# A change to a kernel

A Trainium2 kernel in raw Bass. Each change is traced through the code before it is run; then its result is given, and at the end why.

## The inputs

From the reference program:

~~~python
D_MODEL = 1024
BATCH = 1
SEQ = 1024
DEPTH = 1
N_MIXERS = 4
EPS = 1e-6
SB_HEADS = 16
SB_HEAD_DIM = D_MODEL // SB_HEADS
SB_WIDTH = SB_HEADS * SB_HEAD_DIM
SB_BLOCK = 128
HG_HEAD_DIM = 128
HG_WIDTH = D_MODEL
HG_HEADS = HG_WIDTH // HG_HEAD_DIM
HG_CHUNK = 64
M2_WIDTH = 2 * D_MODEL
M2_HEAD_DIM = 64
M2_HEADS = M2_WIDTH // M2_HEAD_DIM
M2_GROUPS = 8
M2_STATE = 128
M2_CONV = 4
M2_CHUNK = 128
M2_CONV_DIM = M2_WIDTH + 2 * M2_GROUPS * M2_STATE
M2_IN = M2_WIDTH + M2_CONV_DIM + M2_HEADS
RET_HEADS = 4
RET_QK_DIM = D_MODEL // RET_HEADS
RET_V_WIDTH = 2 * D_MODEL
RET_V_DIM = RET_V_WIDTH // RET_HEADS
RET_CHUNK = 128
RET_ROT_BASE = 10000.0
RET_IN = 2 * D_MODEL + 2 * RET_V_WIDTH
kernel_name = "hybrid_interleaved_sb_hgrn2_ssd_retention"
F32 = jnp.float32
_drawn_inputs = setup_inputs
def setup_inputs(seed: int = 0) -> dict:
    key = jax.random.key(seed)
    ks = jax.random.split(key, 24)
    nA, nB, nC, nD = (_layers_of(m) for m in range(N_MIXERS))
    def w(k, shape, fan_in):
        return jax.random.normal(k, shape, F32) * (fan_in ** -0.5)
    def gain(k, shape):
        return 1.0 + 0.02 * jax.random.normal(k, shape, F32)
    dt0 = jnp.exp(jax.random.uniform(ks[12], (nC, M2_HEADS), F32, math.log(1e-3), math.log(1e-1)))
    return {
        "x": jax.random.normal(ks[0], (BATCH, SEQ, D_MODEL), F32),
        "norm_g": gain(ks[1], (DEPTH, D_MODEL)),
        "sb_w_in": w(ks[2], (nA, D_MODEL, 4 * SB_WIDTH), D_MODEL),
        "sb_w_out": w(ks[3], (nA, SB_WIDTH, D_MODEL), SB_WIDTH),
        "hg_w_in": w(ks[4], (nB, D_MODEL, 4 * HG_WIDTH), D_MODEL),
        "hg_lb_logits": 0.5 * jax.random.normal(ks[5], (DEPTH, HG_WIDTH), F32),
        "hg_norm_g": gain(ks[6], (nB, HG_WIDTH)),
        "hg_w_out": w(ks[7], (nB, HG_WIDTH, D_MODEL), HG_WIDTH),
        "m2_w_in": w(ks[8], (nC, D_MODEL, M2_IN), D_MODEL),
        "m2_conv_w": w(ks[9], (nC, M2_CONV, M2_CONV_DIM), M2_CONV),
        "m2_conv_b": 0.02 * jax.random.normal(ks[10], (nC, M2_CONV_DIM), F32),
        "m2_dt_bias": dt0 + jnp.log(-jnp.expm1(-dt0)),
        "m2_a_log": jnp.log(jax.random.uniform(ks[13], (nC, M2_HEADS), F32, 1.0, 16.0)),
        "m2_d": gain(ks[14], (nC, M2_HEADS)),
        "m2_norm_g": gain(ks[15], (nC, M2_WIDTH)),
        "m2_w_out": w(ks[16], (nC, M2_WIDTH, D_MODEL), M2_WIDTH),
        "ret_w_in": w(ks[17], (nD, D_MODEL, RET_IN), D_MODEL),
        "ret_w_out": w(ks[18], (nD, RET_V_WIDTH, D_MODEL), RET_V_WIDTH),
        "final_g": gain(ks[19], (D_MODEL,)),
    }
def setup_inputs(seed=0):
    import zlib
    import numpy as np
    out = dict(_drawn_inputs(seed))
    spreads = {}
    factors = {'norm_g': 4.656, 'final_g': 2.838}
    for name, (base, spread) in spreads.items():
        noise = np.random.default_rng([zlib.crc32(name.encode()), seed]).standard_normal(out[name].shape)
        drawn = base * np.exp(spread * noise) if base else spread * noise
        out[name] = __import__('jax').numpy.asarray(drawn.astype(out[name].dtype))
    for name, factor in factors.items():
        out[name] = (out[name] * factor).astype(out[name].dtype)
    return out
~~~

## The kernel

This version passes the check below. Parts that the changes do not touch are left out, as marked.

~~~python
from contextlib import ExitStack
import concourse.bass as bass
from concourse import mybir
ALU = mybir.AluOpType
ACT = mybir.ActivationFunctionType
F32 = mybir.dt.float32
F32R = mybir.dt.float32r
U8 = mybir.dt.uint8
P = 128
D = 1024
S = 1024
HEADS = 16
HD = D // HEADS
PAIRS = HEADS // 2
KB = D // P
HALF = 512
GQ = HALF // P
SLOTS = 16
EPS = 1e-6
SCALE = HD ** -0.5
UNITS0 = 3
T_PER_PAIR, AV_PER_PAIR = 26, 24
# ... lines 23 to 36 left out
STEADY, LAST = plan(True), plan(False)
FIRST_SKIPS = 8
# ... lines 39 to 42 left out
def av_base(p):
    return AV_PER_PAIR * p - FIRST_SKIPS
def is_last(p):
    return isinstance(p, int) and p == PAIRS - 1
def is_tail(p):
    return isinstance(p, int) and p == PAIRS
def is_first(p):
    return isinstance(p, int) and p == 0
def wait(eng, sem, value):
    if not isinstance(value, int) or value > 0:
        eng.wait_ge(sem, value)
# ... lines 54 to 80 left out
def gate_at(p, s):
    evac = evac_at(p, s)
    if not evac or evac[0] != "g":
        return None
    return evac[1], 2 * p - 1 if s == 0 else 2 * p + evac[1]
PROLOGUE = (("k", 0), ("v", 0), ("q", 0), ("k", 1), ("v", 1), ("q", 1))
ROOTS = 3
X_ACT, X_DVE = (3, 6, 7), (0, 1, 2, 4, 5)
X_SCALED = [(1, X_ACT.index(b) + 1) if b in X_ACT else (0, X_DVE.index(b) + 1) for b in range(KB)]
WARM_UP = 40
X_UNITS = [(b, 0, 2) for b in range(KB)] + [(b, 2, 2) for b in range(KB)] + [(b, GQ, GQ) for b in range(KB)]
UNITS_X = len(X_UNITS)
BANKS = 5
PARTIAL_TILES = 2
ORDER = [*range(PARTIAL_TILES, KB), *range(PARTIAL_TILES), *range(KB, 2 * KB)]
EARLY = [(n, b) for n in [*range(PARTIAL_TILES), *ORDER[:BANKS]] for b in range(PAIRS - 1)]
EARLY_BY_SLOT = {(PAIRS - 1, s): n for s, n in zip(range(8, 16), (2, 2, 2, 1, 4, 3, 3, 3))}
EARLY_BY_SLOT |= {(PAIRS, s): 4 for s in range(5)}
X_COUNT = [sum(ORDER[m] >= PARTIAL_TILES for m in range(at % 4, at + 1, 4)) for at in range(2 * KB)]
PARTIAL_SLOTS = (11, 13)
WO_RING = 4
WO_BY_SLOT = {5: (0,), 6: (1,), 7: (2,), 8: (3,), 9: (4, 5), 10: (6,), 12: (7,)}
WO_BY_TILE = {0: (0, 1), 1: (2,), 2: (3,), 3: (4,), 4: (5,), 5: (6, 7)}
def z_offset(i):
    return 2 * P if P * (i + 1) == HALF + P else 0
def stick_breaking_layer(nc, x, norm_g, w_in, w_out, final_g, out):
    o_hi_dram = nc.dram_tensor("o_hi_scratch", [PAIRS, P, S], F32).ap()
    o_lo_dram = nc.dram_tensor("o_lo_scratch", [PAIRS, P, S], F32).ap()
    with ExitStack() as ctx:
        def sb(name, shape, dt=F32):
            return ctx.enter_context(nc.sbuf_tensor(name, shape, dt))
        def ps(name, shape, dt=F32):
            return ctx.enter_context(nc.psum_tensor(name, shape, dt))
        def sem(name):
            return ctx.enter_context(nc.semaphore(name))
        hT = sb("hT", [P, 2, KB, S], F32R)
        arena = sb("arena", [P, 2, 4, 2 * S], F32R)
        w_raw = sb("w_raw", [P, 2, HALF])
        a_g = [sb("a_group0", [P, GQ, HALF]), sb("a_group1", [P, GQ, S])]
        rest = sb("rest", [P, 2, S + 1])
        aT = sb("aT", [P, 2, 2, HALF], F32R)
        aT_pad = sb("aT_pad", [P, 2, 2 * P], F32R)
        stage = sb("stage", [P, 2, HALF])
        gate = sb("gate", [P, S])
        oT = sb("oT", [P, S])
        o_split = sb("o_split", [P, 2, HALF], F32R)
        ident = sb("ident", [P, P])
        restart = sb("restart", [P, S], U8)
        g_col = sb("g_col", [P, KB])
        ssq = sb("ssq", [P, 2 * KB])
        rstd = sb("rstd", [P, KB])
        mean_sq = sb("mean_sq", [P, KB])
        newton = sb("newton", [P, KB])
        eps_col = sb("eps_col", [P, 1])
        with nc.sbuf_tensor("w_split", [P, 2, 2, KB, P], F32R) as w_split:
            pass
        wo_raw = sb("wo_raw", [P, WO_RING, HALF])
        x_blocks = ([a_g[1][:, b, :] for b in range(4)]
                    + [a_g[0][:, 2 * b:2 * b + 2, :].rearrange("p a n -> p (a n)") for b in range(2)]
                    + [rest[:, b, 0:S] for b in range(2)])
        wq_split = arena[:, 1, 3, :].rearrange("p (l b n) -> p l b n", l=2, b=KB)
        def first_w(n):
            unit, part = n // 2, n % 2
            to = wq_split if unit == 2 else w_split[:, unit % 2]
            return to[:, 0, 4 * part:4 * part + 4, :], to[:, 1, 4 * part:4 * part + 4, :]
        def x_unit(u):
            b, first, count = X_UNITS[u]
            return b, slice(first * P, (first + count) * P), z_banks[u % 4][:, 0:count * P]
        def q_of(par, hh):
            return arena[:, par, 0, hh * S:(hh + 1) * S]
        def k_of(par, hh, swapped):
            return arena[:, par, 2 if swapped else 1, hh * S:(hh + 1) * S]
        def v_of(par):
            return arena[:, par, 3, :].rearrange("p (b x d) -> p b x d", b=KB, x=4)
        def w_out_of(half, hl):
            return arena[:, half, 2 * hl:2 * hl + 2, :].rearrange("p a (b n) -> p (a b) n", n=HALF)
        z_ps = [ps(f"z_ps{b}", [P, S]) for b in range(2)]
        t_ps = [ps(f"t_ps{b}", [P, HALF]) for b in range(2)]
        proj_ps = ps("proj_ps", [P, HALF])
# ... lines 160 to 166 left out
        x_squared = sem("x_squared")
# ... lines 168 to 170 left out
        x_scaled = sem("x_scaled")
        x_scaled_act = sem("x_scaled_act")
        xt_done = sem("xt_done")
        xt_hi = sem("xt_hi")
        xt_lo = sem("xt_lo")
        w_loaded = [sem(f"w_loaded{b}") for b in range(2)]
        w_hi = sem("w_hi")
        w_ready = sem("w_ready")
        proj_done = sem("proj_done")
        stage_ready = sem("stage_ready")
        qk_hi = sem("qk_hi")
        qk_split = sem("qk_split")
        gate_sig = sem("gate_sig")
        gate_ready = sem("gate_ready")
        k_swapped = sem("k_swapped")
        z_ready = sem("z_ready")
# ... lines 187 to 193 left out
        av_done = sem("av_done")
# ... lines 195 to 199 left out
        o_stored = sem("o_stored")
        o_loaded = [[sem(f"o_loaded{half}_{b}") for b in range(PAIRS - 1)] for half in range(2)]
        wo_loaded = [sem(f"wo_loaded{b}") for b in range(WO_RING)]
        wo_hi = sem("wo_hi")
        wo_ready = sem("wo_ready")
        xs_loaded = [sem(f"xs_loaded{n}") for n in range(PARTIAL_TILES)]
# ... lines 206 to 219 left out
        x_squared_dve = sem("x_squared_dve")
        block = ctx.enter_context(nc.Block())
        def wait_wo(eng, n):
            eng.wait_ge(wo_loaded[n % WO_RING], 16 * (n // WO_RING + 1))
            eng.wait_ge(av_done, AV_PER_PAIR * (PAIRS - 1 + n // KB))
        def wo_lo_part(engine, n):
            engine.tensor_tensor(w_out_of(n // KB, 1)[:, n % KB, :], wo_raw[:, n % WO_RING, :],
                                 w_out_of(n // KB, 0)[:, n % KB, :].bitcast(F32), ALU.subtract
                                 ).then_inc(wo_ready, 1)
        y_half = a_g[1][:, :, :].rearrange("p a (b n) -> p (a b) n", b=2)
        def y_of(n):
            return y_half[:, n, :] if n < KB else gate[:, (n % 2) * HALF:(n % 2 + 1) * HALF]
        def out_of(b):
            return [stage[:, 0, :], stage[:, 1, :]] if b % 2 else [oT[:, 0:HALF], oT[:, HALF:S]]
        def split_of(p, half):
            if is_tail(p):
                cols = slice(half * HALF, (half + 1) * HALF)
                return hT[:, 0, PAIRS - 1, cols], hT[:, 1, PAIRS - 1, cols]
            return o_split[:, 0, :], o_split[:, 1, :]
        def load_x_block(eng, b):
            eng.dma_start(x_blocks[b], x[b * P:(b + 1) * P, :]).then_inc(x_loaded[b], 16)
        def over_pairs(eng, slot, last_slot=6):
            for s in range(SLOTS):
                slot(0, 0, s)
            with eng.Fori(0, (PAIRS - 2) // 2) as two:
                for odd in range(2):
                    for s in range(SLOTS):
                        slot(two * 2 + (1 + odd), 1 - odd, s)
            for s in range(SLOTS):
                slot(PAIRS - 1, 1, s)
            for s in range(last_slot + 1):
                slot(PAIRS, 0, s)
        @block.sync
        def _(sp):
            wo_v = w_out.rearrange("(b p) n -> b p n", p=P)
            def load_w(n, half, buf, columns):
                wait(sp, w_ready, n - 1)
                sp.dma_start(w_raw[:, buf, :], w_in[bass.ds(columns, 1), half, :, :]
                             .rearrange("a p n -> (a p) n")).then_inc(w_loaded[buf], 16)
            def swap_k(p, par):
                sp.wait_ge(qk_split, 4 * p + (3 if is_first(p) else 2))
                wait(sp, z_ready, SLOTS * p - SLOTS)
                for hh in range(2):
                    for to in range(2):
                        sp.dma_start(k_of(par, hh, True)[HD * to:HD * to + HD, :].bitcast(F32),
                                     k_of(par, hh, False)[HD * (1 - to):HD * (1 - to) + HD, :].bitcast(F32)
                                     ).then_inc(k_swapped, 16)
            load_x_block(sp, 1)
            kinds = (1, 2, 0)
            for n in range(2 * UNITS0):
                load_w(n, n % 2, n % 2, kinds[n // 2] * KB)
                if n == 1:
                    for b in (3, 5, 7):
                        load_x_block(sp, b)
            for half in range(2):
                load_w(2 * UNITS0 + half, half, half, KB + 1)
            swap_k(0, 0)
            def slot(p, par, s):
                if s % 4 < 2 and not (isinstance(p, int) and p >= PAIRS - 1):
                    m = s // 4
                    columns = p + (2 * KB + 1, 1, 3 * KB, KB + 2)[m]
                    load_w(2 * (UNITS0 + 1 + m) + 8 * p + s % 4, s % 4, s % 4, columns)
                if s in (3, 7) and not is_first(p) and not is_tail(p):
                    half = s // 4
                    sp.wait_ge(o_lo, 2 * p - 1 + half)
                    for dram, hl in ((o_hi_dram, 0), (o_lo_dram, 1)):
                        sp.dma_start(dram[bass.ds(p - 1, 1), :, half * HALF:(half + 1) * HALF]
                                     .rearrange("a p n -> (a p) n"),
                                     o_split[:, hl, :].bitcast(F32)).then_inc(o_stored, 16)
                if s == 5 and not (isinstance(p, int) and p >= PAIRS - 1):
                    swap_k(p + 1, 1 - par)
# ... lines 291 to 296 left out
            for p in (PAIRS - 3, PAIRS - 2):
                for s in range(SLOTS):
# ... lines 299 to 301 left out
                    else:
                        slot(p, p % 2, s)
            def load_wo(n):
                if n == 0:
                    sp.wait_ge(proj_done, 2 * UNITS0 + 8 * (PAIRS - 1))
                wait(sp, wo_ready, n - WO_RING + 1)
                sp.dma_start(wo_raw[:, n % WO_RING, :], wo_v[n % KB, :, (n // KB) * HALF:(n // KB + 1) * HALF]
                             ).then_inc(wo_loaded[n % WO_RING], 16)
            def load_o(half, b):
                cols = slice(half * HALF, (half + 1) * HALF)
                for dram, hl in ((o_hi_dram, 0), (o_lo_dram, 1)):
                    sp.dma_start(hT[:, hl, b, cols].bitcast(F32), dram[b, :, cols]).then_inc(o_loaded[half][b], 16)
            for n in range(WO_RING):
                load_wo(n)
            slot(PAIRS - 1, 1, 3)
            sp.wait_ge(proj_done, 2 * UNITS0 + 8 * (PAIRS - 1) + 1)
            sp.wait_ge(o_stored, 64 * (PAIRS - 2))
            load_o(0, 0)
            load_o(0, 1)
            load_wo(4)
            load_o(0, 2)
            load_wo(5)
            load_o(0, 3)
            slot(PAIRS - 1, 1, 7)
            load_wo(6)
            load_o(0, 4)
            load_o(0, 5)
            load_wo(7)
            sp.wait_ge(o_stored, 64 * (PAIRS - 1))
            load_o(0, PAIRS - 2)
            for n in range(PARTIAL_TILES):
                sp.wait_ge(gate_ready, 2 * PAIRS - 1 + n)
                sp.dma_start(stage[:, n, :], x[n * P:(n + 1) * P, 0:HALF]).then_inc(xs_loaded[n], 16)
            sp.wait_ge(proj_done, 2 * UNITS0 + 8 * (PAIRS - 1) + 2)
            for b in range(PAIRS - 1):
                load_o(1, b)
            def load_x(n):
                wait(sp, y_sum, n - 3)
                if n == 0:
                    sp.wait_ge(t_done, t_base(PAIRS))
                if ORDER[n] < PARTIAL_TILES:
                    return
                b, nh = ORDER[n] % KB, ORDER[n] // KB
                sp.dma_start(a_g[0][:, n % 4, :], x[b * P:(b + 1) * P, nh * HALF:(nh + 1) * HALF]
                             ).then_inc(xr_loaded[n % 4], 16)
            for n in range(KB, KB + WO_RING):
                load_wo(n)
            sp.wait_ge(a_ready, SLOTS * PAIRS)
            sp.dma_start(rest[:, 1, 0:S], final_g.rearrange("(a n) -> a n", a=1).to_broadcast([P, S])
                         ).then_inc(fg_loaded, 16)
# ... lines 352 to 360 left out
        def _(pe):
# ... lines 362 to 374 left out
            def transpose_x(u):
# ... lines 376 to 382 left out
                last.then_inc(xt_done, 1)
            def project_first(unit, bank, cols, b):
                weights = wq_split if unit == 2 else w_split[:, unit]
                for n, (wl, hl) in enumerate(((0, 0), (0, 1), (1, 0))):
                    mm = nc.tensor.matmul(bank, weights[:, wl, b, :], hT[:, hl, b, cols],
                                          start=(b == 0 and n == 0), stop=(b == KB - 1 and n == 2))
                return mm
            pe.wait_ge(consts_ready, 2)
            for n in range(WARM_UP):
                nc.tensor.transpose(z_banks[0][:, 0:P], ident[:, :], ident[:, :])
            for u in range(4):
                transpose_x(u)
            for quarter in range(2):
                for unit, bank in enumerate((proj_ps, o_ps)):
                    cols = slice(quarter * 2 * P, (quarter + 1) * 2 * P)
                    for b in range(KB):
                        pe.wait_ge(xt_lo, KB * quarter + b + 1)
                        pe.wait_ge(w_ready, 2 * unit + b // 4 + 1)
                        mm = project_first(unit, bank[:, cols], cols, b)
                        if quarter == 0 and b // 4 == unit:
# ... lines 403 to 405 left out
                    if quarter == 1:
                        mm.then_inc(proj_done, 1)
            for h, (kind, half) in enumerate(PROLOGUE):
                if h < 2:
# ... lines 410 to 477 left out
            def slot(p, par, s):
                q_late = is_first(p) and s == 0
                if q_late:
                    project_part(p, s)
                    transpose_v(1, 1, 4, 0)
                if not is_tail(p):
                    for block in {0: (s, s + 1), 1: ()}.get(s % 8, (s,)):
                        scores(p, par, block)
                if v_t_at(p, s) is not None:
                    t = v_t_at(p, s)
                    transpose_v(t_base(p) + t, t % 2, 2 * UNITS0 + 8 * p + 2 + (s == 8), int(s == 8))
                if not is_tail(p) and s in proj_slots(p) and not q_late:
                    project_part(p, s)
                if isinstance(p, int):
                    for _ in range(EARLY_BY_SLOT.get((p, s), 0)):
                        project_out(*early.pop(0))
                for t, av, ahh, grp, j in av_at(p, s):
                    apar = 1 - par if s < 5 else par
                    pe.wait_ge(t_lo, t_base(p) + t + 1)
                    if j == 0:
                        group = {1: -1, 5: 0, 9: 1, 13: 2}[s]
                        wait(pe, o_summed, 4 * p + group)
                    rel = max(0, j - GQ * grp)
                    for hl in range(2):
                        if rel == GQ - 1:
                            c, moving = HALF - 2 * P, aT_pad[:, hl, :]
                        else:
                            c = rel * P
                            moving = aT[:, av % 2, hl, c:HALF]
                        mm = nc.tensor.matmul(o_ps[:, c:HALF], v_of(apar)[:, j, 2 * ahh:2 * ahh + 2, :]
                                              .rearrange("p x d -> p (x d)"), moving,
                                              start=(j == 0 and hl == 0),
                                              stop=(j == GQ * (grp + 1) - 1 and hl == 1))
                    mm.then_inc(av_done, 1)
                for t, av, thh, grp, j in units_at(p, s):
                    wait(pe, t_lo, t_base(p) + t - 1)
                    if j == 0:
                        pe.wait_ge(a_ready, SLOTS * p + (0 if s < 4 else 4 * (s // 4)))
                    for i2 in range(max(0, j - GQ * grp), GQ):
                        last = nc.tensor.transpose(t_ps[t % 2][:, i2 * P:(i2 + 1) * P],
                                                   a_g[grp][:, i2, j * P:(j + 1) * P], ident[:, :])
                    last.then_inc(t_done, 1)
# ... lines 520 to 522 left out
            for n in ORDER:
                for b in range(PAIRS - 1 if n in [*ORDER[:BANKS], *range(PARTIAL_TILES)] else 0, KB):
                    mm = project_out(n, b)
                mm.then_inc(y_done, 1)
        @block.scalar
        def _(act):
            for b in range(0, KB, 2):
                load_x_block(act, b)
            act.wait_ge(consts_ready, 2)
            def root(cols, ready, count):
                act.wait_ge(ready, count)
                nc.scalar.activation(rstd[:, cols], ssq[:, cols], ACT.Sqrt, scale=1.0 / D,
                                     bias=eps_col[:, :]).then_inc(root_ready, 1)
            nc.scalar.activation(newton[:, 0:1], eps_col[:, :], ACT.Sqrt).then_inc(table_loaded, 1)
            def square_x(n, b):
                act.wait_ge(x_loaded[b], 16)
                wait(act, x_squared, n)
                nc.scalar.activation(oT[:, :], x_blocks[b], ACT.Square,
                                     accum_out=ssq[:, b:b + 1]).then_inc(x_squared, 1)
            def hi_x(u):
                b, cols, bank = x_unit(u)
                act.wait_ge(xt_done, u + 1)
                nc.scalar.activation(hT[:, 0, b, cols], bank, ACT.Copy, scale=g_col[:, b:b + 1]).then_inc(xt_hi, 1)
            def scale_x(b, number):
                act.wait_ge(rstd_ready, 5 * number)
                nc.scalar.activation(x_blocks[b], x_blocks[b], ACT.Copy, scale=rstd[:, b:b + 1]
                                     ).then_inc(x_scaled_act, 1)
            def hi_first_w(n):
                act.wait_ge(w_loaded[n % 2], 16 * (n // 2 + 1))
                nc.scalar.activation(first_w(n)[0], w_raw[:, n % 2, :].rearrange("p (b n) -> p b n", b=4),
                                     ACT.Copy).then_inc(w_hi, 1)
            square_x(0, 0)
            act.wait_ge(x_squared_dve, 1)
            root(slice(0, 2), x_squared, 1)
            hi_first_w(0)
            hi_first_w(1)
            square_x(1, 2)
            act.wait_ge(g_loaded, 16)
            for u in range(4):
                hi_x(u)
            square_x(2, 3)
            root(slice(2, 4), x_squared, 3)
            for u in range(4, KB):
                hi_x(u)
            scale_x(3, 2)
            for u in range(KB, 2 * KB):
                hi_x(u)
                if u in (KB + 1, KB + 3):
                    square_x(3 + (u - KB) // 2, 4 + u - KB - 1)
            act.wait_ge(x_squared_dve, 3)
            root(slice(4, 8), x_squared, 5)
            scale_x(6, 3)
            scale_x(7, 3)
            def v_hi(par, half, t_index, t_bank):
                act.wait_ge(t_done, t_index + 1)
                nc.scalar.activation(v_of(par)[:, GQ * half:GQ * half + GQ, 0:4:3, :],
                                     t_ps[t_bank][:, :].rearrange("p (b x d) -> p b x d", b=GQ, x=2),
                                     ACT.Copy).then_inc(t_hi, 1)
            def to_stage(bank, h, buf):
                act.wait_ge(proj_done, h + 1)
                nc.scalar.activation(stage[:, buf, :], bank[:, :], ACT.Copy).then_inc(stage_ready, 1)
            for h, (kind, half) in enumerate(PROLOGUE):
                if h in (2, 4, 5):
                    act.wait_ge(qk_split, {2: 1, 4: 2, 5: 3}[h])
                if h == 3:
                    act.wait_ge(t_done, 1)
                to_stage((proj_ps, o_ps)[h % 2], h, h % 2)
                if h == 1:
                    for u in range(2 * KB, UNITS_X):
                        hi_x(u)
                    v_hi(0, 0, 0, 0)
            def heads_hi(kind, par, half):
                cols = slice(half * HALF, (half + 1) * HALF)
                for hh in range(2):
                    rows = slice(HD * hh, HD * hh + HD)
                    to = q_of(par, hh) if kind == "q" else k_of(par, hh, False)
                    last = nc.scalar.activation(to[rows, cols], stage[rows, half, :], ACT.Copy)
                last.then_inc(qk_hi, 1)
            def split_hi_w(ring, part, unit):
                act.wait_ge(proj_done, 2 * unit - 2)
                act.wait_ge(w_loaded[part], 16 * unit + 16)
                nc.scalar.activation(w_split[:, ring, 0, 4 * part:4 * part + 4, :],
                                     w_raw[:, part, :].rearrange("p (b n) -> p b n", b=4), ACT.Copy
                                     ).then_inc(w_hi, 1)
            v_hi(0, 1, 1, 1)
            act.wait_ge(w_hi, 2 * UNITS0 + 2)
            def slot(p, par, s):
                evac = evac_at(p, s)
# ... lines 611 to 658 left out
                width, grp, first = P * (i + 1), i // GQ, z_offset(i)
                act.wait_ge(z_ready, SLOTS * p + s + 1)
                wait(act, a_ready, SLOTS * p + s - 1)
                nc.scalar.activation(rest[:, s % 2, S - width:S], z_ps[s % 2][:, first:first + width], ACT.Sigmoid,
                                     scale=-SCALE).then_inc(rest_ready, 1)
# ... lines 664 to 666 left out
                    t = v_t_at(p, s)
                    v_hi(1 - par, s // 8, t_base(p) + t, t % 2)
                if s % 4 in (1, 2) and not is_last(p):
                    split_hi_w((UNITS0 + 1 + s // 4) % 2, s % 4 - 1, UNITS0 + 4 * p + s // 4 + 1)
                if is_last(p):
                    for n in WO_BY_SLOT.get(s, ()):
                        wait_wo(act, n)
                        nc.scalar.activation(w_out_of(0, 0)[:, n, :], wo_raw[:, n % WO_RING, :], ACT.Copy
                                             ).then_inc(wo_hi, 1)
            over_pairs(act, slot)
            for at, n in enumerate(ORDER):
                act.wait_ge(y_sum, at + 1)
                wait(act, y_squared, at)
# ... lines 680 to 692 left out
                        act.dma_start(out[b * P:(b + 1) * P, HALF:S], out_of(b)[1]).then_inc(stored[b % 2], 16)
            for odd in range(2):
                act.wait_ge(stored[odd], 16 * KB)
        @block.vector
        def _(dve):
            def next_w(n):
                dve.wait_ge(w_loaded[n % 2], 16 * (n // 2 + 1))
                nc.vector.tensor_copy(first_w(n)[0], w_raw[:, n % 2, :].rearrange("p (b n) -> p b n", b=4)
                                      ).then_inc(w_hi, 1)
            def rsqrt_steps(cols, n):
                r, m, t = rstd[:, cols], mean_sq[:, cols], newton[:, cols]
                nc.vector.tensor_scalar(m, ssq[:, cols], 1.0 / D, EPS, ALU.mult, ALU.add).then_inc(mean_ready, 1)
                yield
                dve.wait_ge(root_ready, n + 1)
                nc.vector.reciprocal(r, r).then_inc(rstd_ready, 1)
                yield
                dve.wait_ge(mean_ready, n + 1)
                dve.wait_ge(rstd_ready, 5 * n + 1)
                nc.vector.tensor_tensor(t, r, r, ALU.mult).then_inc(rstd_ready, 1)
                yield
                dve.wait_ge(rstd_ready, 5 * n + 2)
                nc.vector.tensor_tensor(t, t, m, ALU.mult).then_inc(rstd_ready, 1)
                yield
                dve.wait_ge(rstd_ready, 5 * n + 3)
                nc.vector.tensor_scalar(t, t, -0.5, 1.5, ALU.mult, ALU.add).then_inc(rstd_ready, 1)
                yield
                dve.wait_ge(rstd_ready, 5 * n + 4)
                nc.vector.tensor_tensor(r, r, t, ALU.mult).then_inc(rstd_ready, 1)
                dve.wait_ge(rstd_ready, 5 * n + 5)
                yield
            def rsqrt(cols, n):
                for _ in rsqrt_steps(cols, n):
                    pass
# ... lines 726 to 728 left out
            def square_x(n, b):
                dve.wait_ge(x_loaded[b], 16)
                wait(dve, x_squared_dve, n)
                nc.vector.tensor_tensor_reduce(gate[:, :], x_blocks[b], x_blocks[b], 1.0, 0.0, ALU.mult, ALU.add,
                                               ssq[:, b:b + 1]).then_inc(x_squared_dve, 1)
            def scale_x(blocks):
                for b in blocks:
                    nc.vector.tensor_scalar(x_blocks[b], x_blocks[b], rstd[:, b:b + 1], None,
                                            ALU.mult).then_inc(x_scaled, 1)
            def lo_x(u):
                b, cols, bank = x_unit(u)
                dve.wait_ge(xt_hi, u + 1)
                nc.vector.scalar_tensor_tensor(hT[:, 1, b, cols], bank, g_col[:, b:b + 1],
                                               hT[:, 0, b, cols].bitcast(F32), ALU.mult, ALU.subtract
                                               ).then_inc(xt_lo, 1)
            square_x(0, 1)
            dve.wait_ge(table_loaded, 1)
            dve.wait_ge(x_squared_dve, 1)
            dve.wait_ge(x_squared, 1)
            rsqrt(slice(0, 2), 0)
            scale_x(X_DVE[:2])
            dve.wait_ge(g_loaded, 16)
            for u in range(4):
                lo_x(u)
            next_w(2)
            dve.wait_ge(x_squared, 3)
            root_of_second = rsqrt_steps(slice(2, 4), 1)
            for u in range(4, KB):
                next(root_of_second)
                lo_x(u)
                if u == KB - 4:
                    next_w(3)
            for _ in root_of_second:
                pass
            scale_x(X_DVE[2:3])
            square_x(1, 5)
            for u in range(KB, 2 * KB):
                lo_x(u)
                if u == KB + 3:
                    square_x(2, 7)
                if u in (KB + 4, KB + 5):
                    next_w(u - KB)
            dve.wait_ge(x_squared, 5)
            dve.wait_ge(x_squared_dve, 3)
            rsqrt(slice(4, 8), 2)
            scale_x(X_DVE[3:])
            def heads_hi(kind, par, half, h, buf):
                dve.wait_ge(stage_ready, h + 1)
                cols = slice(half * HALF, (half + 1) * HALF)
                for hh in range(2):
                    rows = slice(HD * hh, HD * hh + HD)
                    to = q_of(par, hh) if kind == "q" else k_of(par, hh, False)
                    last = nc.vector.tensor_copy(to[rows, cols], stage[rows, buf, :])
                last.then_inc(qk_hi, 1)
# ... lines 783 to 836 left out
            def slot(p, par, s):
                if is_last(p):
                    heads_out(p, s)
                evac = evac_at(p, s)
                if evac:
                    kind, half, h = evac
                    if kind in "kq":
                        heads_lo(kind, 1 - par, half, half, 4 * p + 5 + half + (2 if kind == "q" else 0))
                if gate_at(p, s):
                    half, number = gate_at(p, s)
                    dve.wait_ge(gate_sig, number + 1)
                    cols = slice(half * HALF, (half + 1) * HALF)
                    nc.vector.tensor_tensor(gate[:, cols], stage[:, half, :], gate[:, cols], ALU.mult
                                            ).then_inc(gate_ready, 1)
                if not is_last(p):
                    heads_out(p, s)
                if s in (2, 6) and not is_first(p):
                    half = s // 4
                    dve.wait_ge(o_hi, 2 * p - 1 + half)
                    hi, lo = split_of(p, half)
                    nc.vector.tensor_tensor(lo, oT[:, half * HALF:(half + 1) * HALF], hi.bitcast(F32),
                                            ALU.subtract).then_inc(o_lo, 1)
                if is_tail(p):
                    return
                width = P * (s % 8 + 1)
                span = rest[:, s % 2, S - 1:(S - 1 - width if width < S else None):-1]
                if is_first(p) and s == 0:
                    dve.wait_ge(restart_ready, 1)
                dve.wait_ge(rest_ready, SLOTS * p + s + 1)
                nc.vector.tensor_tensor_scan(span, span, restart[:, S - 1:(S - 1 - width if width < S else None):-1],
                                             0.0, ALU.mult, ALU.max).then_inc(scan_done, 1)
                if v_t_at(p, s) is not None:
                    t = v_t_at(p, s)
                    v_lo(1 - par, s // 8, t_base(p) + t, t % 2)
                if is_last(p):
                    for n in WO_BY_SLOT.get(s, ()):
                        dve.wait_ge(wo_hi, n + 1)
                        wo_lo_part(nc.vector, n)
                if is_last(p) and s in PARTIAL_SLOTS:
                    n = PARTIAL_SLOTS.index(s)
                    dve.wait_ge(partial_done, n + 1)
                    dve.wait_ge(xs_loaded[n], 16)
                    nc.vector.tensor_tensor(stage[:, n, :], proj_ps[:, :], stage[:, n, :], ALU.add
                                            ).then_inc(partial_sum, 1)
            over_pairs(dve, slot)
            def weigh(b, half):
                nc.vector.tensor_tensor(out_of(b)[half], y_of(b + KB * half),
                                        rest[:, 1, half * HALF:(half + 1) * HALF], ALU.mult
                                        ).then_inc(y_weighted, 1)
            for at, n in enumerate(ORDER):
# ... lines 887 to 891 left out
                        dve.wait_ge(fg_loaded, 16)
                    wait(dve, stored[b % 2], 32 * (b // 2))
                    dve.wait_ge(y_sum, at)
                    weigh(b, 0)
                dve.wait_ge(y_done, at + 1)
                if n < PARTIAL_TILES:
                    addend = stage[:, n, :]
                else:
                    dve.wait_ge(xr_loaded[at % 4], 16 * X_COUNT[at])
                    addend = a_g[0][:, at % 4, :]
                if n >= KB:
                    wait(dve, y_squared, n - 1)
                nc.vector.tensor_tensor(y_of(n), y_banks[at % BANKS][:, :], addend, ALU.add
# ... lines 905 to 918 left out
        def _(pool):
            pool.dma_start(g_col[:, :], norm_g).then_inc(g_loaded, 16)
            nc.gpsimd.memset(ident[:, :], 0.0).then_inc(zeros_ready, 1)
            pool.wait_ge(zeros_ready, 1)
            nc.gpsimd.affine_select(out=ident[:, :], in_=ident[:, :], compare_op=ALU.not_equal, fill=1.0, base=0,
                                    pattern=[[-1, P]], channel_multiplier=1).then_inc(consts_ready, 1)
            nc.gpsimd.memset(restart[:, 0:S - P], 0)
            pool.wait_ge(consts_ready, 2)
            nc.gpsimd.tensor_copy(restart[:, S - P:S], ident[:, :]).then_inc(restart_ready, 1)
            def lo_first_w(n):
                pool.wait_ge(w_hi, n + 1)
                hi, lo = first_w(n)
                nc.gpsimd.tensor_tensor(lo, w_raw[:, n % 2, :].rearrange("p (b n) -> p b n", b=4),
                                        hi.bitcast(F32), ALU.subtract).then_inc(w_ready, 1)
            def lo_w(n, ring, part):
                pool.wait_ge(w_hi, n + 1)
                to = w_split[:, ring, :, 4 * part:4 * part + 4, :]
                nc.gpsimd.tensor_tensor(to[:, 1], w_raw[:, part, :].rearrange("p (b n) -> p b n", b=4),
                                        to[:, 0].bitcast(F32), ALU.subtract).then_inc(w_ready, 1)
            for n in range(2 * UNITS0 + 2):
                lo_first_w(n)
            def slot(p, par, s):
                if s in (1, 5) and not is_first(p):
                    half = s // 4
                    pool.wait_ge(o_summed, 4 * p - 1 + half)
                    pool.wait_ge(gate_ready, 2 * p - 1 + half)
                    cols = slice(half * HALF, (half + 1) * HALF)
                    nc.gpsimd.tensor_tensor(oT[:, cols], oT[:, cols], gate[:, cols], ALU.mult
                                            ).then_inc(o_gated, 1)
                if is_tail(p):
                    return
                i = s % 8
                width = P * (i + 1)
                a = a_g[i // GQ][:, i % GQ, 0:width]
                if is_first(p) and s == 0:
                    pool.wait_ge(consts_ready, 2)
                pool.wait_ge(beta_ready, SLOTS * p + s + 1)
                pool.wait_ge(scan_done, SLOTS * p + s + 1)
                nc.gpsimd.tensor_tensor(a, a, rest[:, s % 2, S + 1 - width:S + 1], ALU.mult
                                        ).then_inc(a_ready, 1)
                if s % 2 and not is_last(p):
                    part = s % 4 // 2
                    lo_w(2 * (UNITS0 + 4 * p + s // 4 + 1) + part, (UNITS0 + 1 + s // 4) % 2, part)
            over_pairs(pool, slot)
            for n in range(KB, 2 * KB):
                pool.wait_ge(wo_hi, n + 1)
                wo_lo_part(nc.gpsimd, n)
def kernel(**inputs):
# ... lines 967 to 979 left out
    aps = {name: nc.dram_tensor(name, a.shape, F32, kind="ExternalInput").ap() for name, a in arrays.items()}
    out = nc.dram_tensor("out", [S, D], F32, kind="ExternalOutput").ap()
# ... lines 982 to 985 left out
~~~

## The check

Each version is built for the chip and then run in the instruction-level simulator with its race detector on. The run must end, and the outputs must be finite and agree with the reference within bounds. A version can fail by a data race, a semaphore race, a deadlock, NaN or inf, wrong values, a read of memory that it has not written, or a refusal by the build. The simulator fills memory that was never written with NaN and refuses most reads of bytes that still belong to an earlier tile.

## Change 1, to the kernel above

~~~diff
--- before.py
+++ after.py
@@ -85,21 +85,22 @@
     return evac[1], 2 * p - 1 if s == 0 else 2 * p + evac[1]
 PROLOGUE = (("k", 0), ("v", 0), ("q", 0), ("k", 1), ("v", 1), ("q", 1))
 ROOTS = 3
-X_ACT, X_DVE = (3, 6, 7), (0, 1, 2, 4, 5)
+X_ACT, X_DVE = (1, 3, 6, 7), (0, 2, 4, 5)
 X_SCALED = [(1, X_ACT.index(b) + 1) if b in X_ACT else (0, X_DVE.index(b) + 1) for b in range(KB)]
-WARM_UP = 40
+WARM_UP = 54
+STILL_WARM = 4
 X_UNITS = [(b, 0, 2) for b in range(KB)] + [(b, 2, 2) for b in range(KB)] + [(b, GQ, GQ) for b in range(KB)]
 UNITS_X = len(X_UNITS)
 BANKS = 5
-PARTIAL_TILES = 2
+PARTIAL_TILES = 3
 ORDER = [*range(PARTIAL_TILES, KB), *range(PARTIAL_TILES), *range(KB, 2 * KB)]
 EARLY = [(n, b) for n in [*range(PARTIAL_TILES), *ORDER[:BANKS]] for b in range(PAIRS - 1)]
-EARLY_BY_SLOT = {(PAIRS - 1, s): n for s, n in zip(range(8, 16), (2, 2, 2, 1, 4, 3, 3, 3))}
+EARLY_BY_SLOT = {(PAIRS - 1, s): n for s, n in zip(range(8, 16), (7, 3, 2, 2, 4, 3, 4, 3))}
 EARLY_BY_SLOT |= {(PAIRS, s): 4 for s in range(5)}
 X_COUNT = [sum(ORDER[m] >= PARTIAL_TILES for m in range(at % 4, at + 1, 4)) for at in range(2 * KB)]
-PARTIAL_SLOTS = (11, 13)
+PARTIAL_SLOTS = (8, 11, 13)
 WO_RING = 4
-WO_BY_SLOT = {5: (0,), 6: (1,), 7: (2,), 8: (3,), 9: (4, 5), 10: (6,), 12: (7,)}
+WO_BY_SLOT = {1: (0,), 2: (1,), 3: (2,), 4: (3,), 5: (4,), 6: (5,), 7: (6,), 9: (7,)}
 WO_BY_TILE = {0: (0, 1), 1: (2,), 2: (3,), 3: (4,), 4: (5,), 5: (6, 7)}
 def z_offset(i):
     return 2 * P if P * (i + 1) == HALF + P else 0
@@ -117,7 +118,6 @@
         arena = sb("arena", [P, 2, 4, 2 * S], F32R)
         w_raw = sb("w_raw", [P, 2, HALF])
         a_g = [sb("a_group0", [P, GQ, HALF]), sb("a_group1", [P, GQ, S])]
-        rest = sb("rest", [P, 2, S + 1])
         aT = sb("aT", [P, 2, 2, HALF], F32R)
         aT_pad = sb("aT_pad", [P, 2, 2 * P], F32R)
         stage = sb("stage", [P, 2, HALF])
@@ -125,6 +125,7 @@
         oT = sb("oT", [P, S])
         o_split = sb("o_split", [P, 2, HALF], F32R)
         ident = sb("ident", [P, P])
+        rest = sb("rest", [P, 2, S + 1])
         restart = sb("restart", [P, S], U8)
         g_col = sb("g_col", [P, KB])
         ssq = sb("ssq", [P, 2 * KB])
@@ -139,6 +140,9 @@
                     + [a_g[0][:, 2 * b:2 * b + 2, :].rearrange("p a n -> p (a n)") for b in range(2)]
                     + [rest[:, b, 0:S] for b in range(2)])
         wq_split = arena[:, 1, 3, :].rearrange("p (l b n) -> p l b n", l=2, b=KB)
+        def first_raw(n):
+            home = stage[:, n % 2, :] if n in (2, 3) else w_raw[:, n % 2, :]
+            return home.rearrange("p (b n) -> p b n", b=4)
         def first_w(n):
             unit, part = n // 2, n % 2
             to = wq_split if unit == 2 else w_split[:, unit % 2]
@@ -174,6 +178,7 @@
         xt_hi = sem("xt_hi")
         xt_lo = sem("xt_lo")
         w_loaded = [sem(f"w_loaded{b}") for b in range(2)]
+        wv_loaded = [sem(f"wv_loaded{b}") for b in range(2)]
         w_hi = sem("w_hi")
         w_ready = sem("w_ready")
         proj_done = sem("proj_done")
@@ -226,6 +231,8 @@
             engine.tensor_tensor(w_out_of(n // KB, 1)[:, n % KB, :], wo_raw[:, n % WO_RING, :],
                                  w_out_of(n // KB, 0)[:, n % KB, :].bitcast(F32), ALU.subtract
                                  ).then_inc(wo_ready, 1)
+        def home_of(n):
+            return stage[:, n, :] if n < 2 else w_raw[:, n - 2, :]
         y_half = a_g[1][:, :, :].rearrange("p a (b n) -> p (a b) n", b=2)
         def y_of(n):
             return y_half[:, n, :] if n < KB else gate[:, (n % 2) * HALF:(n % 2 + 1) * HALF]
@@ -238,6 +245,14 @@
             return o_split[:, 0, :], o_split[:, 1, :]
         def load_x_block(eng, b):
             eng.dma_start(x_blocks[b], x[b * P:(b + 1) * P, :]).then_inc(x_loaded[b], 16)
+        def load_first_w(eng, n):
+            eng.dma_start(first_raw(n).rearrange("p b n -> p (b n)"), w_in[(KB, 2 * KB, 0)[n // 2], n % 2, :, :]
+                          ).then_inc((wv_loaded if n in (2, 3) else w_loaded)[n % 2], 16)
+        def wait_first_w(eng, n):
+            if n in (2, 3):
+                eng.wait_ge(wv_loaded[n % 2], 16)
+            else:
+                eng.wait_ge(w_loaded[n % 2], 16 * max(n // 2, 1))
         def over_pairs(eng, slot, last_slot=6):
             for s in range(SLOTS):
                 slot(0, 0, s)
@@ -265,12 +280,15 @@
                                      k_of(par, hh, False)[HD * (1 - to):HD * (1 - to) + HD, :].bitcast(F32)
                                      ).then_inc(k_swapped, 16)
             load_x_block(sp, 1)
-            kinds = (1, 2, 0)
-            for n in range(2 * UNITS0):
-                load_w(n, n % 2, n % 2, kinds[n // 2] * KB)
-                if n == 1:
-                    for b in (3, 5, 7):
-                        load_x_block(sp, b)
+            load_first_w(sp, 0)
+            load_x_block(sp, 3)
+            for n in (2, 3):
+                load_first_w(sp, n)
+            for b in (5, 7):
+                load_x_block(sp, b)
+            for n in (4, 5):
+                sp.wait_ge(w_ready, n - 3)
+                load_first_w(sp, n)
             for half in range(2):
                 load_w(2 * UNITS0 + half, half, half, KB + 1)
             swap_k(0, 0)
@@ -311,30 +329,35 @@
                 cols = slice(half * HALF, (half + 1) * HALF)
                 for dram, hl in ((o_hi_dram, 0), (o_lo_dram, 1)):
                     sp.dma_start(hT[:, hl, b, cols].bitcast(F32), dram[b, :, cols]).then_inc(o_loaded[half][b], 16)
-            for n in range(WO_RING):
+            def load_xs(n):
+                if n < 2:
+                    sp.wait_ge(gate_ready, 2 * PAIRS - 1 + n)
+                else:
+                    sp.wait_ge(w_ready, 2 * UNITS0 + 2 + 8 * (PAIRS - 1))
+                sp.dma_start(home_of(n), x[n * P:(n + 1) * P, 0:HALF]).then_inc(xs_loaded[n], 16)
+            for n in range(WO_RING + 1):
                 load_wo(n)
             slot(PAIRS - 1, 1, 3)
+            load_wo(5)
             sp.wait_ge(proj_done, 2 * UNITS0 + 8 * (PAIRS - 1) + 1)
             sp.wait_ge(o_stored, 64 * (PAIRS - 2))
-            load_o(0, 0)
-            load_o(0, 1)
-            load_wo(4)
-            load_o(0, 2)
-            load_wo(5)
-            load_o(0, 3)
+            for b in range(3):
+                load_o(0, b)
+            load_wo(6)
+            for b in range(3, PAIRS - 2):
+                load_o(0, b)
+            sp.wait_ge(o_stored, 64 * (PAIRS - 2) + 32)
+            load_o(0, PAIRS - 2)
+            load_xs(0)
             slot(PAIRS - 1, 1, 7)
-            load_wo(6)
-            load_o(0, 4)
-            load_o(0, 5)
             load_wo(7)
+            load_xs(2)
+            sp.wait_ge(proj_done, 2 * UNITS0 + 8 * (PAIRS - 1) + 2)
             sp.wait_ge(o_stored, 64 * (PAIRS - 1))
-            load_o(0, PAIRS - 2)
-            for n in range(PARTIAL_TILES):
-                sp.wait_ge(gate_ready, 2 * PAIRS - 1 + n)
-                sp.dma_start(stage[:, n, :], x[n * P:(n + 1) * P, 0:HALF]).then_inc(xs_loaded[n], 16)
-            sp.wait_ge(proj_done, 2 * UNITS0 + 8 * (PAIRS - 1) + 2)
             for b in range(PAIRS - 1):
                 load_o(1, b)
+                if b == 3:
+                    load_xs(1)
             def load_x(n):
                 wait(sp, y_sum, n - 3)
                 if n == 0:
@@ -392,6 +415,8 @@
                 nc.tensor.transpose(z_banks[0][:, 0:P], ident[:, :], ident[:, :])
             for u in range(4):
                 transpose_x(u)
+            for n in range(STILL_WARM):
+                nc.tensor.transpose(t_ps[0][:, 0:P], ident[:, :], ident[:, :])
             for quarter in range(2):
                 for unit, bank in enumerate((proj_ps, o_ps)):
                     cols = slice(quarter * 2 * P, (quarter + 1) * 2 * P)
@@ -526,7 +551,10 @@
                 mm.then_inc(y_done, 1)
         @block.scalar
         def _(act):
-            for b in range(0, KB, 2):
+            for b in (0, 2):
+                load_x_block(act, b)
+            load_first_w(act, 1)
+            for b in (4, 6):
                 load_x_block(act, b)
             act.wait_ge(consts_ready, 2)
             def root(cols, ready, count):
@@ -548,29 +576,30 @@
                 nc.scalar.activation(x_blocks[b], x_blocks[b], ACT.Copy, scale=rstd[:, b:b + 1]
                                      ).then_inc(x_scaled_act, 1)
             def hi_first_w(n):
-                act.wait_ge(w_loaded[n % 2], 16 * (n // 2 + 1))
-                nc.scalar.activation(first_w(n)[0], w_raw[:, n % 2, :].rearrange("p (b n) -> p b n", b=4),
-                                     ACT.Copy).then_inc(w_hi, 1)
+                wait_first_w(act, n)
+                nc.scalar.activation(first_w(n)[0], first_raw(n), ACT.Copy).then_inc(w_hi, 1)
             square_x(0, 0)
             act.wait_ge(x_squared_dve, 1)
             root(slice(0, 2), x_squared, 1)
             hi_first_w(0)
-            hi_first_w(1)
-            square_x(1, 2)
+            scale_x(1, 1)
             act.wait_ge(g_loaded, 16)
             for u in range(4):
                 hi_x(u)
-            square_x(2, 3)
-            root(slice(2, 4), x_squared, 3)
-            for u in range(4, KB):
+            square_x(1, 3)
+            hi_x(4)
+            act.wait_ge(x_squared_dve, 2)
+            root(slice(2, 4), x_squared, 2)
+            for u in range(5, KB):
                 hi_x(u)
+            square_x(2, 4)
             scale_x(3, 2)
             for u in range(KB, 2 * KB):
                 hi_x(u)
-                if u in (KB + 1, KB + 3):
-                    square_x(3 + (u - KB) // 2, 4 + u - KB - 1)
-            act.wait_ge(x_squared_dve, 3)
-            root(slice(4, 8), x_squared, 5)
+                if u == KB + 3:
+                    square_x(3, 6)
+            act.wait_ge(x_squared_dve, 4)
+            root(slice(4, 8), x_squared, 4)
             scale_x(6, 3)
             scale_x(7, 3)
             def v_hi(par, half, t_index, t_bank):
@@ -584,6 +613,8 @@
             for h, (kind, half) in enumerate(PROLOGUE):
                 if h in (2, 4, 5):
                     act.wait_ge(qk_split, {2: 1, 4: 2, 5: 3}[h])
+                if h < 2:
+                    act.wait_ge(w_ready, 3 + h)
                 if h == 3:
                     act.wait_ge(t_done, 1)
                 to_stage((proj_ps, o_ps)[h % 2], h, h % 2)
@@ -600,7 +631,7 @@
                 last.then_inc(qk_hi, 1)
             def split_hi_w(ring, part, unit):
                 act.wait_ge(proj_done, 2 * unit - 2)
-                act.wait_ge(w_loaded[part], 16 * unit + 16)
+                act.wait_ge(w_loaded[part], 16 * unit)
                 nc.scalar.activation(w_split[:, ring, 0, 4 * part:4 * part + 4, :],
                                      w_raw[:, part, :].rearrange("p (b n) -> p b n", b=4), ACT.Copy
                                      ).then_inc(w_hi, 1)
@@ -670,7 +701,8 @@
                     split_hi_w((UNITS0 + 1 + s // 4) % 2, s % 4 - 1, UNITS0 + 4 * p + s // 4 + 1)
                 if is_last(p):
                     for n in WO_BY_SLOT.get(s, ()):
-                        wait_wo(act, n)
+                        act.wait_ge(wo_loaded[n % WO_RING], 16 * (n // WO_RING + 1))
+                        act.wait_ge(z_ready, SLOTS * (PAIRS - 1))
                         nc.scalar.activation(w_out_of(0, 0)[:, n, :], wo_raw[:, n % WO_RING, :], ACT.Copy
                                              ).then_inc(wo_hi, 1)
             over_pairs(act, slot)
@@ -696,9 +728,8 @@
         @block.vector
         def _(dve):
             def next_w(n):
-                dve.wait_ge(w_loaded[n % 2], 16 * (n // 2 + 1))
-                nc.vector.tensor_copy(first_w(n)[0], w_raw[:, n % 2, :].rearrange("p (b n) -> p b n", b=4)
-                                      ).then_inc(w_hi, 1)
+                wait_first_w(dve, n)
+                nc.vector.tensor_copy(first_w(n)[0], first_raw(n)).then_inc(w_hi, 1)
             def rsqrt_steps(cols, n):
                 r, m, t = rstd[:, cols], mean_sq[:, cols], newton[:, cols]
                 nc.vector.tensor_scalar(m, ssq[:, cols], 1.0 / D, EPS, ALU.mult, ALU.add).then_inc(mean_ready, 1)
@@ -746,32 +777,35 @@
             dve.wait_ge(x_squared_dve, 1)
             dve.wait_ge(x_squared, 1)
             rsqrt(slice(0, 2), 0)
-            scale_x(X_DVE[:2])
+            scale_x(X_DVE[:1])
+            square_x(1, 2)
             dve.wait_ge(g_loaded, 16)
             for u in range(4):
                 lo_x(u)
-            next_w(2)
-            dve.wait_ge(x_squared, 3)
+                if u in (1, 3):
+                    next_w((u + 1) // 2)
+            dve.wait_ge(x_squared, 2)
+            dve.wait_ge(x_squared_dve, 2)
             root_of_second = rsqrt_steps(slice(2, 4), 1)
             for u in range(4, KB):
                 next(root_of_second)
                 lo_x(u)
-                if u == KB - 4:
+                if u == KB - 3:
                     next_w(3)
             for _ in root_of_second:
                 pass
-            scale_x(X_DVE[2:3])
-            square_x(1, 5)
+            scale_x(X_DVE[1:2])
+            square_x(2, 5)
             for u in range(KB, 2 * KB):
                 lo_x(u)
                 if u == KB + 3:
-                    square_x(2, 7)
-                if u in (KB + 4, KB + 5):
-                    next_w(u - KB)
-            dve.wait_ge(x_squared, 5)
-            dve.wait_ge(x_squared_dve, 3)
+                    square_x(3, 7)
+                if u in (KB + 5, KB + 6):
+                    next_w(u - KB - 1)
+            dve.wait_ge(x_squared, 4)
+            dve.wait_ge(x_squared_dve, 4)
             rsqrt(slice(4, 8), 2)
-            scale_x(X_DVE[3:])
+            scale_x(X_DVE[2:])
             def heads_hi(kind, par, half, h, buf):
                 dve.wait_ge(stage_ready, h + 1)
                 cols = slice(half * HALF, (half + 1) * HALF)
@@ -871,12 +905,14 @@
                 if is_last(p):
                     for n in WO_BY_SLOT.get(s, ()):
                         dve.wait_ge(wo_hi, n + 1)
+                        if n >= KB // 2:
+                            dve.wait_ge(av_done, AV_PER_PAIR * (PAIRS - 1))
                         wo_lo_part(nc.vector, n)
                 if is_last(p) and s in PARTIAL_SLOTS:
                     n = PARTIAL_SLOTS.index(s)
                     dve.wait_ge(partial_done, n + 1)
                     dve.wait_ge(xs_loaded[n], 16)
-                    nc.vector.tensor_tensor(stage[:, n, :], proj_ps[:, :], stage[:, n, :], ALU.add
+                    nc.vector.tensor_tensor(home_of(n), proj_ps[:, :], home_of(n), ALU.add
                                             ).then_inc(partial_sum, 1)
             over_pairs(dve, slot)
             def weigh(b, half):
@@ -895,7 +931,7 @@
                     weigh(b, 0)
                 dve.wait_ge(y_done, at + 1)
                 if n < PARTIAL_TILES:
-                    addend = stage[:, n, :]
+                    addend = home_of(n)
                 else:
                     dve.wait_ge(xr_loaded[at % 4], 16 * X_COUNT[at])
                     addend = a_g[0][:, at % 4, :]
@@ -928,8 +964,9 @@
             def lo_first_w(n):
                 pool.wait_ge(w_hi, n + 1)
                 hi, lo = first_w(n)
-                nc.gpsimd.tensor_tensor(lo, w_raw[:, n % 2, :].rearrange("p (b n) -> p b n", b=4),
-                                        hi.bitcast(F32), ALU.subtract).then_inc(w_ready, 1)
+                if n == 0:
+                    pool.wait_ge(x_scaled, 1)
+                nc.gpsimd.tensor_tensor(lo, first_raw(n), hi.bitcast(F32), ALU.subtract).then_inc(w_ready, 1)
             def lo_w(n, ring, part):
                 pool.wait_ge(w_hi, n + 1)
                 to = w_split[:, ring, :, 4 * part:4 * part + 4, :]
~~~

### Trace

1. Hunks in order.
 - Constants: block 1 moves from X_DVE to X_ACT, WARM_UP is 54, STILL_WARM is new, PARTIAL_TILES is 3, and EARLY_BY_SLOT, PARTIAL_SLOTS and WO_BY_SLOT are earlier or longer.
 - `rest` is declared later, size unchanged.
 - `first_raw` homes weight parts 2 and 3 in `stage`; `wv_loaded` is new.
 - `home_of` puts partial tile 2 in `w_raw[:, 0]`.
 - `load_first_w` and `wait_first_w` replace the loop of `load_w`.
 - SP's ending is reordered around `load_xs`.
 - PE gains four transposes into `t_ps[0]`.
 - ACT starts one weight DMA, takes other squares and scales, has new `w_ready` waits in the prologue, counts `16 * unit`, and uses `z_ready` for `wo` hi parts.
 - DVE takes other squares, `next_w(1)`, and an `av_done` wait for n >= 4.
 - Pool's first lo part waits on `x_scaled`.

2. New homes. Do parts 2 and 3 in `stage` collide with prologue stage writes? `to_stage` for h=0 waits `w_ready` 3 and for h=1 waits 4. Pool's lo parts run 0, 1, 2, 3, each incrementing after reading `first_raw(n)`, and each follows its hi part through `w_hi`. `act.wait_ge(w_ready, 3 + h)` therefore closes both readers.

3. `w_raw` reuse. Loads 4 and 5 wait `w_ready` 1 and 2, so lo 0 and lo 1 have read buffers 0 and 1. Load 6 waits n-1 = 5, lo part 4; load 7 waits 6. Each buffer is free when refilled.

4. Counts on `w_loaded`. Buffer 0 receives n=0, 4, 6, 8: 16, 32, 48, 64. `16 * max(n // 2, 1)` gives 16, 32, 48 for n=0, 4, 6. `split_hi_w` for unit 4 (n=8) waits 64, and for unit 31 (n=62) waits 496: loads 0, 4, 6, ..., 62 number 31, and 31·16 = 496. These agree. Parts 2 and 3 each have their own semaphore at 16.

5. `w_hi` has two producers. Could DVE's part 1 satisfy Pool's `w_hi` 1 before ACT's part 0? `next_w(1)` follows `lo_x(1)`, which waits `xt_hi` 2; `hi_x(1)` stands behind `hi_first_w(0)` on ACT, whose queue the Trainium skill's PSUM page calls strict FIFO. Parts 1 (u=1), 2 (u=3), 3 (u=5), 4 and 5 (u=13, 14) follow on DVE alone. Count n+1 means parts 0 to n.

6. Squares and scales. ACT squares 0, 3, 4, 6; DVE squares 1, 2, 5, 7: all eight, four each. Columns 2:4 need blocks 2 (DVE count 2) and 3 (ACT count 2), and both engines wait exactly those; columns 4:8 wait 4 and 4. DVE scales 0, 2, 4, 5 and ACT 1, 3, 6, 7, matching X_SCALED positions. `scale_x(1, 1)` follows `act.wait_ge(x_squared_dve, 1)`, so DVE's read of block 1 is over, and `rstd_ready` 5 supplies its column.

7. Can the start stall in a cycle? Pool's lo 0 needs `x_scaled` 1, which DVE makes before any `lo_x`. PE's b=4 of unit 0 needs `w_ready` 2, hence DVE after `lo_x(1)`, with PE having issued units 0 to 3 already. DVE's second generator step at u=5 needs root 2, which ACT issues after `hi_x(4)`; PE issues that transpose in quarter 0 (its lines are partly left out). DVE's part 3 at u=5 needs only its DMA. No printed edge points back.

8. PE's extra transposes write `t_ps[0][:, 0:P]`, fp32 with fp32 identity. No other engine reads `t_ps` before `t_done`, and the next writer is PE itself. `WARM_UP` stays in `z_banks[0]` before `transpose_x(0)`. Nothing is accumulated there.

9. `wo_raw` lies over the freed `w_split`: 4·512·4 = 8192 bytes, exactly ring 0 (2·8·128·4). `load_wo(0)` waits `proj_done` 62, units 0 to 30, of which 30 is the last on ring 0; unit 31 reads ring 1. Loading sooner is safe.

10. Earlier `w_out` hi parts. Half 0 hi is `arena[:, 0, 0:2]`, q and unswapped k of parity 0, last used by pair 6's scores. `z_ready` 16·7 = 112 means those are complete. Lo parts 0 to 3 fall in index 2, swapped k, also read by scores and ordered through `wo_hi`. Lo parts 4 to 7 fall in index 3, pair 6's v: does a late av matmul still read it? `if n >= KB // 2` waits `av_done` 168 = 24·7, and `av_base(7)` = 160 leaves eight av steps for the early slots of p=7. DVE meets this at slot 5, and `apar` switches at s=5, so the count does not depend on later DVE slots. The guard matches the region.

11. SP's ring. `load_wo(4)` needs `wo_ready` 1 (DVE slot 1); 5 needs 2; 6 needs 3; 7 needs 4. Consumption of 4, 5, 6, 7 is at slots 5, 6, 7, 9. SP's store at slot 3 needs `o_lo` 13, made at DVE slot 2, before ACT blocks at slot 6 for part 5. Part 6 follows `proj_done` 63, whose PE slot is in the left-out plan.

12. Stored output. After `slot(PAIRS - 1, 1, 3)` exactly 384 + 32 = 416 is issued, so `64 * (PAIRS - 2) + 32` requires every store so far, including pair 6's half 0. `load_o(0, 6)` reads only that half. Half 1 waits 448 and `proj_done` 64.

13. Partial tiles. EARLY: 8·7 = 56 blocks; slots 8 to 15 take 7+3+2+2+4+3+4+3 = 28, the tail 20, leaving 8 for left-out lines. Tile 0 ends in slot 8, tile 1 at 3+2+2 in slot 11, tile 2 at 4+3 in slot 13: precisely PARTIAL_SLOTS. PE's early work precedes that slot's av and units, so DVE's `partial_done` wait does not block them first. Tile 0 needs w_out parts 0 to 6, finished by DVE slot 7. Waits inside `project_out` are not printed.

14. Do the residuals arrive? `load_xs(0)` and `(1)` wait `gate_ready` 15 and 16, their stage buffers' last reads. Tile 2 overwrites `w_raw[:, 0]` after `w_ready` 6+2+56 = 64, the total, so every raw reader is done; `home_of` serves both sum and addend. Slot 8 needs gate 15 by then, and slot 11 needs gate 16. The plan giving those slots is left out; tile 0 already began in `proj_ps` at slot 8 in the version above, which suggests that the gate halves have left it by then.

15. Ending. ORDER becomes 3 to 7, 0, 1, 2, 8 and up. Positions 5, 6, 7 load no x, and X_COUNT skips them: at 9 it counts 1 and 9, giving 2. The three addends are consumed before n >= KB starts writing `stage` through `out_of`. Space is level, because `rest` only moves.

16. Weighing: no printed line yields a certain fault. The riskiest access is the earlier overwrite of parity 0's arena, closed by `act.wait_ge(z_ready, SLOTS * (PAIRS - 1))` with `dve.wait_ge(av_done, AV_PER_PAIR * (PAIRS - 1))`. What remains is a possible deadlock if the left-out plan places a gate half later than slot 8 needs. The forecast is a pass.

Verdict before the run: it passes the check (chance of passing: 80 in 100).

### Result

The version passed the check. It also gave the right result on a Trainium2 chip.

## Why change 1 passed

A near version failed with a semaphore race:

~~~text
SemaphoreRace: Activation (I-3401) waits for semaphore $120 w_loaded0 >= 16, which can be met by SP (I-53) (incremented it to 16) and also by SP (I-55) (incremented it to 32): on hardware the wait may pass after either.
~~~

From that version to this one:

~~~diff
--- before.py
+++ after.py
@@ -179,4 +179,5 @@
         xt_lo = sem("xt_lo")
         w_loaded = [sem(f"w_loaded{b}") for b in range(2)]
+        wv_loaded = [sem(f"wv_loaded{b}") for b in range(2)]
         w_hi = sem("w_hi")
         w_ready = sem("w_ready")
@@ -247,5 +248,10 @@
         def load_first_w(eng, n):
             eng.dma_start(first_raw(n).rearrange("p b n -> p (b n)"), w_in[(KB, 2 * KB, 0)[n // 2], n % 2, :, :]
-                          ).then_inc(w_loaded[n % 2], 16)
+                          ).then_inc((wv_loaded if n in (2, 3) else w_loaded)[n % 2], 16)
+        def wait_first_w(eng, n):
+            if n in (2, 3):
+                eng.wait_ge(wv_loaded[n % 2], 16)
+            else:
+                eng.wait_ge(w_loaded[n % 2], 16 * max(n // 2, 1))
         def over_pairs(eng, slot, last_slot=6):
             for s in range(SLOTS):
@@ -571,5 +577,5 @@
                                      ).then_inc(x_scaled_act, 1)
             def hi_first_w(n):
-                act.wait_ge(w_loaded[n % 2], 16 * (n // 2 + 1))
+                wait_first_w(act, n)
                 nc.scalar.activation(first_w(n)[0], first_raw(n), ACT.Copy).then_inc(w_hi, 1)
             square_x(0, 0)
@@ -626,5 +632,5 @@
             def split_hi_w(ring, part, unit):
                 act.wait_ge(proj_done, 2 * unit - 2)
-                act.wait_ge(w_loaded[part], 16 * unit + 16)
+                act.wait_ge(w_loaded[part], 16 * unit)
                 nc.scalar.activation(w_split[:, ring, 0, 4 * part:4 * part + 4, :],
                                      w_raw[:, part, :].rearrange("p (b n) -> p b n", b=4), ACT.Copy
@@ -723,5 +729,5 @@
         def _(dve):
             def next_w(n):
-                dve.wait_ge(w_loaded[n % 2], 16 * (n // 2 + 1))
+                wait_first_w(dve, n)
                 nc.vector.tensor_copy(first_w(n)[0], first_raw(n)).then_inc(w_hi, 1)
             def rsqrt_steps(cols, n):
~~~

The delicate place is the counting on `w_loaded`. SP now issues `load_first_w(sp, 0)` and then part 2 without any wait between them; the old `load_w` held each load from part 2 on behind `wait(sp, w_ready, n - 1)`, so part 2's load could not be issued until part 0 had been consumed.

In the near version both loads incremented `w_loaded[0]`. The message shows it: ACT waits for `w_loaded0 >= 16`, and one SP increment takes it to 16 (I-53), another to 32 (I-55). These are likely the loads of parts 0 and 2. The DMA skill page gives the chip's reason: each of up to 16 engines posts its own +1, so two DMAs in flight on one semaphore can reach 16 before the first has landed. Reading `w_raw` early on a chip is not run.

The line that keeps this version right is `(wv_loaded if n in (2, 3) else w_loaded)[n % 2]`. The next increment of `w_loaded[0]` is then part 4, behind `sp.wait_ge(w_ready, n - 3)`, that is 1, which Pool gives only after the hi part that passed the wait. With one increment fewer, the waits become `16 * max(n // 2, 1)` and `16 * unit`. The rule comes from the message and the skill page.

The trace in hindsight. The forecast was right. Steps 3 and 4 hold what decides it: the reload behind `w_ready` 1 and 2, and `wv_loaded` apart at 16; but step 4 only checks that counts agree and never asks whether two unordered loads could meet one wait. Recounts hold: 31·16 = 496, 28 + 20 + 8 = 56, 24·7 = 168. Step 13's "before that slot's av and units" is right, though `scores` and `project_part` come earlier still.

Step 16's riskiest access is not the one that the near version broke. Step 14's "suggests" is a guess over left-out `evac_at`; steps 7, 11 and 13 also lean on left-out lines. The pass settles step 16's doubt of a deadlock.

To carry over. When loads that waited for the previous buffer's consumer are issued early into separate buffers, check that every increment which a wait on their semaphore does not count is ordered after that wait or after the increments that it counts, and then recount every later threshold on it.
